# A change to a kernel

A Trainium2 kernel in raw Bass. Each change is traced through the code before it is run; then its result is given, and at the end why.

## The inputs

From the reference program:

~~~python
D_MODEL = 1024
BATCH = 1
SEQ = 2048
DEPTH = 1
D_MIX = D_MODEL
HEAD_DIM = 64
W_A = D_MIX // 4
W_B = D_MIX // 4
W_C = D_MIX - W_A - W_B
N_HEADS_A = W_A // HEAD_DIM
N_Q_HEADS = W_C // HEAD_DIM
GQA_GROUP = 4
N_KV_HEADS = N_Q_HEADS // GQA_GROUP
KV_W = N_KV_HEADS * HEAD_DIM
CHUNK = 128
CONV_WIDTH = 31
CONV_PAD = CONV_WIDTH // 2
WINDOW = 128
BLOCK = 128
N_BUCKETS = 32
MAX_DISTANCE = 128
LN_EPS = 1e-5
NEG_INF = -1e30
DEEPNORM_ALPHA = (2 * DEPTH) ** 0.25
DEEPNORM_BETA = (8 * DEPTH) ** -0.25
SPLITS = (W_A, W_A, W_A,
          W_B, W_B, W_B,
          W_C, KV_W, KV_W, W_C)
D_IN = 3 * W_A + 3 * W_B + 2 * W_C + 2 * KV_W
ATTN_WIDTH = 3 * D_MODEL // 4
N_ATTN_HEADS = ATTN_WIDTH // HEAD_DIM
CONV_WIDTH_2 = D_MODEL - ATTN_WIDTH
MIX_WIDTH = ATTN_WIDTH + CONV_WIDTH_2
IN_WIDTH = 4 * ATTN_WIDTH + 4 * CONV_WIDTH_2
CONV_K = 3
DILATED_PATTERNS = ((128, 1), (512, 4), (2048, 16))
ROPE_THETA = 10000.0
NORM_EPS = 1e-6
_drawn_inputs = setup_inputs
def setup_inputs(seed=0):
    out = dict(first_inputs(seed))
    for name, value in second_inputs(seed + 1).items():
        if name != "x":
            out[name + "_2"] = value
    return out
def setup_inputs(seed=0):
    import zlib
    import numpy as np
    out = dict(_drawn_inputs(seed))
    spreads = {}
    factors = {'gmlp_ln_g': 7.308,
     'gmlp_ln_b': 8.0,
     'b_spatial': 3.601,
     'conv_b': 8.0,
     'conv_ln_g': 6.17,
     'conv_ln_b': 8.0,
     'attn_sink': 64.0,
     'rel_bias': 3.238,
     'norm_pre_g_2': 3.735,
     'norm_post_g_2': 46.444}
    for name, (base, spread) in spreads.items():
        noise = np.random.default_rng([zlib.crc32(name.encode()), seed]).standard_normal(out[name].shape)
        drawn = base * np.exp(spread * noise) if base else spread * noise
        out[name] = __import__('jax').numpy.asarray(drawn.astype(out[name].dtype))
    for name, factor in factors.items():
        out[name] = (out[name] * factor).astype(out[name].dtype)
    return out
~~~

## The kernel

This version passes the check below. Parts that the changes do not touch are left out, as marked.

~~~python
import concourse.bass as bass
from concourse import mybir
F32 = mybir.dt.float32
FR = mybir.dt.float32r
FH = mybir.dt.float16
BF = mybir.dt.bfloat16
ALU = mybir.AluOpType
ACT = mybir.ActivationFunctionType
S, D = 2048, 1024
NT = S // 128
NEG = -1e30
LN_EPS = 1e-5
RMS_EPS = 1e-6
DEEPNORM = 2 ** 0.25
PATTERNS = (1, 4, 16)
PSCALE = 1024.0
# ... lines 17 to 35 left out
    def wait(self, *after):
        for sem, n in flat(after):
            if self.seen.get(sem, 0) < n:
                self.seen[sem] = n
                self.eng.wait_ge(sem.h, n)
    def do(self, fn, *after, sem=None, by=1):
        self.wait(*after)
        ins = fn(self.eng)
        if sem is None:
            return None
        ins.then_inc(sem.h, by)
        return sem.bump(by)
class Ring:
    def __init__(self, bufs, sems=None):
        self.bufs, self.sems = bufs, sems
        self.free = [[] for _ in bufs]
        self.i = -1
    def take(self):
        self.i = (self.i + 1) % len(self.bufs)
        free, self.free[self.i] = self.free[self.i], []
        return self.i, self.bufs[self.i], free
def two_block_program(nc, A, out, ctx, stack):
    pe, act, dve, pool, sp = (Queue(e) for e in (nc.tensor, nc.scalar, nc.vector, nc.gpsimd, nc.sync))
    queues = (pe, act, dve, pool, sp)
    sems = []
# ... lines 61 to 66 left out
    def f(ap):
        return ap.bitcast(F32)
    p_tr, p_mm, p_s, p_pt, p_o = (sem("pe_" + n) for n in ("tr", "mm", "s", "pt", "o"))
    a_ev, a_hi, a_ex, a_pt = (sem("act_" + n) for n in ("ev", "hi", "ex", "pt"))
    d_st, d_ev, d_lo, d_mx, d_nm, d_pt, d_cv = (sem("dve_" + n) for n in ("st", "ev", "lo", "mx", "nm", "pt", "cv"))
    g_pw, g_w, g_el = (sem("pool_" + n) for n in ("pw", "w", "el"))
    m_const = sem("dma_const")
    slot_sems = {}
    def slots(name, n):
        if name not in slot_sems:
            slot_sems[name] = [sem(f"dma_{name}{i}") for i in range(n)]
        return slot_sems[name]
    marked = {}
    def phase_end():
        new = [(s, s.n) for s in sems if s.n > marked.get(s, 0)]
# ... lines 82 to 85 left out
    def sb(name, shape, dt=F32, scope=ctx):
        return scope.enter_context(nc.sbuf_tensor(name, shape, dt))
    banks = [ctx.enter_context(nc.psum_tensor(f"bank{i}", [128, 512], F32)) for i in range(8)]
    bank_free = [[] for _ in range(8)]
# ... lines 90 to 92 left out
        def take(self):
            self.i = (self.i + 1) % len(self.ids)
            b = self.ids[self.i]
            free, bank_free[b] = bank_free[b], []
            return b, banks[b], free
    def copy_hi(q):
        return (lambda e, o, i: e.activation(o, i, ACT.Copy)) if q is act else (lambda e, o, i: e.tensor_copy(o, i))
    ident = sb("ident", [128, 128])
    sink = sb("sink", [128, 8])
# ... lines 102 to 113 left out
    for dst, src in (
        (ident[:], A["c_ident"]),
        (sink[:], A["attn_sink"].partition_broadcast(128).rearrange("p a h -> p (a h)")),
        (gT[:], A["ln_in_g"].rearrange("(t p) -> p t", p=128)),
        (bT[:], A["ln_in_b"].rearrange("(t p) -> p t", p=128)),
        (g2T[:], A["norm_pre_g_2"].rearrange("(t p) -> p t", p=128)),
# ... lines 120 to 191 left out
        def __init__(self, tag, scope, w, n=2, width=256):
# ... lines 193 to 196 left out
        def load(self, cols, hi=None, lo=None):
            i, raw, free = self.raw.take()
            at = 0
            for c, n in cols:
                t = sp.do(lambda e, raw=raw, at=at, c=c, n=n: e.dma_start(raw[:, :, at:at + n], self.w[:, :, c:c + n]),
                          free, sem=self.raw.sems[i], by=16)
                at += n
            j = None
            hfree = []
            if hi is None:
                j, hb, hfree = self.hi.take()
                hi, lo = hb[:], self.lo[j][:]
            t_h = pool.do(lambda e, raw=raw, hi=hi: e.tensor_copy(hi, raw[:]), t, hfree, sem=g_w)
            t_l = pool.do(lambda e, raw=raw, hi=hi, lo=lo: e.tensor_tensor(lo, raw[:], f(hi), ALU.subtract), t_h, sem=g_w)
            self.raw.free[i] = [t_l]
            return j, hi, lo, t_l
# ... lines 213 to 221 left out
    class Dense:
        def __init__(self, weights, xh, xl, bk):
            self.w, self.xh, self.xl, self.bk, self.loaded = weights, xh, xl, bk, []
        def load(self, chunk):
            self.loaded.append((chunk, self.w.load(chunk[0])))
        def group(self, chunk, w, g, ready=None):
            (cols, kind, evacuate), (j, wh, wl, t_w) = chunk, w
            xh, xl = self.xh, self.xl
            pe.wait(t_w, ready)
            steps = {"f": ("f0", "f1"), "n": ("n0", "n1"), "fv": ("f0", "v")}[kind]
            for step in steps:
                b, bank, bfree = self.bk.take()
                pe.wait(bfree)
                if step[0] == "f":
                    u = int(step[1])
                    fs, ss = slice(128 * u, 128 * u + 128), slice(512 * g, 512 * g + 512)
                    t = products(bank[:], lambda k: (wh[:, k, fs], wl[:, k, fs]), lambda k: (xh[:, k, ss], xl[:, k, ss]), 8, p_mm)
                    i = 4 * u + g
                elif step[0] == "n":
                    i = 2 * g + int(step[1])
                    for u in range(2):
                        ss = slice(256 * i + 128 * u, 256 * i + 128 * u + 128)
                        t = products(bank[:, 256 * u:256 * u + 256], lambda k: (xh[:, k, ss], xl[:, k, ss]),
                                     lambda k: (wh[:, k, :], wl[:, k, :]), 8, p_mm)
                else:
                    i = 4 + g
                    for u in range(4):
                        ss = slice(512 * g + 128 * u, 512 * g + 128 * u + 128)
                        t = products(bank[:, 128 * u:128 * u + 128], lambda k: (xh[:, k, ss], xl[:, k, ss]),
                                     lambda k: (wh[:, k, 128:256], wl[:, k, 128:256]), 8, p_mm)
                bank_free[b] = flat_list(evacuate(bank, i, t))
                self.w.hi.free[j] = [t]
        def run(self, chunks, then=None):
# ... lines 255 to 257 left out
            for n, c in enumerate(chunks):
                if n + 1 < len(order):
                    self.load(order[n + 1])
                chunk, w = self.loaded.pop(0)
# ... lines 262 to 264 left out
        def run_with_norm(self, norm, first, then):
            for c in first:
                self.load(c)
            norm.scale(0)
            for g in range(4):
# ... lines 270 to 279 stand in the diff
        def __init__(self, tag, scope, n=3, t=2):
            self.f = Ring([sb(f"{tag}s{i}", [128, 512], scope=scope) for i in range(n)], slots("sf", 4))
            self.h = Ring([sb(f"{tag}sh{i}", [128, 512], FR, scope=scope) for i in range(2)], slots("sh", 2))
            self.l = Ring([sb(f"{tag}sl{i}", [128, 512], FR, scope=scope) for i in range(2)], slots("sl", 2))
            self.t = Ring([sb(f"{tag}st{i}", [128, 512], scope=scope) for i in range(t)])
        def store(self, ring, i, buf, dst, src, after):
            t = sp.do(lambda e: e.dma_start(dst, src), after, sem=ring.sems[i], by=16)
# ... lines 287 to 289 left out
        def plain(self, dst_of, func, scale=1.0):
            def evacuate(bank, i, t):
                j, buf, free = self.f.take()
# ... lines 293 to 297 left out
        def silu2(self, dst_of):
            def evacuate(bank, i, t):
# ... lines 300 to 302 left out
                t2 = dve.do(lambda e: e.scalar_tensor_tensor(buf[:], tb[:], 1.0, bank[:], ALU.add, ALU.mult), t1, free, sem=d_ev)
# ... lines 304 to 308 left out
        def split(self, src, scale, t, hi_dst, lo_dst, shape=None):
# ... lines 310 to 344 left out
    qh, ql = scratch("qh", [512, S]), scratch("ql", [512, S])
    kh, kl = scratch("kh", [128, S]), scratch("kl", [128, S])
# ... lines 347 to 398 left out
                        t1 = act.do(lambda e: e.activation(ain[:, cols], bank[:], ACT.Copy, scale=0.5), t, conv_state["free"], sem=a_ev)
# ... lines 400 to 439 left out
    with stack() as s1:
# ... lines 441 to 458 left out
                def load(i, dst, src):
                    return sp.do(lambda e: e.dma_start(dst, src), sem=ld[i], by=16)
# ... lines 461 to 528 left out
        with stack() as sc:
            bias = sb("bias", [128, 8, 384], scope=sc)
            with stack() as s2:
# ... lines 532 to 544 left out
                t5 = dve.do(lambda e, bank=bank: e.tensor_tensor(tt[:], bank[0:8, :], mrow[:], ALU.add), t4, t3, sem=d_ev)
                bank_free[b] = [t5]
                t6 = sp.do(lambda e: e.dma_start(toep, tt[:]), t5, sem=ld[3], by=16)
                for h in range(8):
                    src = bass.AP(toep.tensor, h * 512, [[1, 128], [1, 384]])
                    t7 = sp.do(lambda e, src=src, h=h: e.dma_start(brev[:, h, :], src), t6, sem=ld[4], by=16)
                for h in range(8):
                    b, bank, bfree = bk.take()
                    t8 = pe.do(lambda e, h=h, bank=bank: e.matmul(bank[:, 0:384], flip[:], brev[:, h, :], start=True, stop=True), bfree, t7, t_fl, sem=p_mm)
                    t9 = act.do(lambda e, h=h, bank=bank: e.activation(bias[:, h, :], bank[:, 0:384], ACT.Copy, scale=-1.0), t8, sem=a_ev)
                    bank_free[b] = [t9]
                phase_end()
            kT = [sb(f"kT{n}", [128, S], FR, scope=sc) for n in ("A", "B", "l")]
# ... lines 558 to 569 stand in the diff
            t_k = sp.do(lambda e: e.dma_start(f(kT[2][:]), kl), sem=ld[0], by=16)
# ... lines 571 to 642 stand in the diff
                                                      m_[:, 3, :].unsqueeze(2).to_broadcast([128, 8, 64]), ALU.mult), t4, t, sem=d_ev)
                bank_free[b] = [t5]
                mx.free[qs["mxi"]] = [t5]
                i, g, gfree = qs["gate"]
# ... lines 647 to 683 stand in the diff
            wl_ = sb(f"{tag}L", [128, 8, D], FR, scope=scope)
            raw = Ring([sb(f"{tag}R{i}", [128, 8, 256], scope=scope) for i in range(2)], slots("w", 2))
            wv = w.rearrange("(t p) n -> p t n", p=128)
            toks = []
            for c in range(4):
                i, r, free = raw.take()
                cs = slice(256 * c, 256 * c + 256)
                t = sp.do(lambda e, r=r, cs=cs: e.dma_start(r[:], wv[:, :, cs]), free, sem=raw.sems[i], by=16)
                t1 = act.do(lambda e, r=r, cs=cs: e.activation(wh_[:, :, cs], r[:], ACT.Copy), t, sem=a_hi)
                t2 = dve.do(lambda e, r=r, cs=cs: e.tensor_tensor(wl_[:, :, cs], r[:], f(wh_[:, :, cs]), ALU.subtract), t1, sem=d_lo)
# ... lines 694 to 745 left out
                    t_n = pool.do(lambda e, xb=xb: e.tensor_tensor(xb[:], xb[:], bc["pb"][:], ALU.add), t_n, sem=g_el)
# ... lines 747 to 751 left out
    k2h, k2l = scratch("k2h", [768, S]), scratch("k2l", [768, S])
    v23 = scratch("v23", [S, 12 * 192], BF)
    sg2 = scratch("sg2", [S, 768])
    c2h, c2l = scratch("c2h", [256, S]), scratch("c2l", [256, S])
    part = [[scratch(f"part{i}_{j}", [S, 132]) for j in range(6)] for i in range(3)]
    y2 = scratch("y2", [S, 768])
    with stack() as sc:
# ... lines 759 to 773 left out
        with stack() as s2:
            stg = Stage("s2", s2, n=0)
            cosT = sb("cosT", [128, S], scope=s2)
# ... lines 777 to 780 left out
            t_cs = sp.do(lambda e: e.dma_start(cosT[:], A["c_cos"]), sem=ld[0], by=16)
            t_cs = sp.do(lambda e: e.dma_start(sinT[:], A["c_sin"]), sem=ld[0], by=16)
            rbk = Banks([6, 7])
            rope_todo = []
            def rope_flush():
                while rope_todo:
                    (k, qb, t1, dh, dl, r, c) = rope_todo.pop(0)
                    rb, rbank, rfree = rbk.take()
                    t2 = pe.do(lambda e: e.matmul(rbank[:], rotm[:], qb[:], start=True, stop=True), t1, rfree, t_rot, sem=p_mm)
# ... lines 790 to 796 stand in the diff
            def rope_evac(dh, dl, r0, scale):
                def evacuate(bank, i, t):
                    r, c = r0 + 128 * (i // 4), 512 * (i % 4)
                    rope_flush()
                    k, qb, qfree = qf.take()
                    t1 = act.do(lambda e: e.activation(qb[:], bank[:], ACT.Copy, scale=scale), t, qfree, sem=a_ev)
# ... lines 803 to 815 left out
        with stack() as s2:
# ... lines 817 to 822 left out
            def hc_chunk(c):
                state = {}
                def evacuate(bank, i, t):
# ... lines 826 to 829 left out
                        state[i] = act.do(lambda e: e.activation(uin[:, cols], bank[:], ACT.Copy), t, cs["free"], sem=a_ev)
                        return state[i]
                    t2 = dve.do(lambda e: e.tensor_tensor(uin[:, cols], bank[:], uin[:, cols], ALU.mult), t, state[i - 4], sem=d_cv)
# ... lines 833 to 841 left out
            def bg_chunk(c):
                state = {}
                def evacuate(bank, i, t):
# ... lines 845 to 850 left out
                    t1 = act.do(lambda e: e.activation(tb[:], bank[:], ACT.Tanh, scale=0.5), t, tfree, sem=a_ev)
                    t2 = dve.do(lambda e: e.scalar_tensor_tensor(tb[:], tb[:], 1.0, bank[:], ALU.add, ALU.mult), t1, sem=d_cv)
                    t3 = dve.do(lambda e: e.scalar_tensor_tensor(tb[:], tb[:], 0.5, acc[:, cols], ALU.mult, ALU.mult), t2, state[i - 4], sem=d_cv)
                    t4 = stg.split(tb[:], 1.0, t3, c2h[128 * c:128 * c + 128, cols], c2l[128 * c:128 * c + 128, cols])
# ... lines 855 to 858 left out
            gates = [([(G2 + 256 * c, 256)], "n", stg.silu2(nat(sg2, 256 * c))) for c in range(3)]
            chunks = [hc0, ([(B2, 128), (GC2, 128)], "f", bg_chunk(0)), gates[0],
                      ([(H2 + 128, 128), (C2 + 128, 128)], "f", hc_chunk(1)), ([(B2 + 128, 128), (GC2 + 128, 128)], "f", bg_chunk(1)),
                      *gates[1:]]
            mm.run(chunks)
            phase_end()
    with stack() as sc:
# ... lines 866 to 877 stand in the diff
        t_mask = sp.do(lambda e: e.dma_start(mask2[:], A["c_mask2"]), sem=ld[0], by=16)
        yo = slots("yo", 1)
        sbk, tbk, obk = Banks([0, 1, 2, 3]), Banks([4, 5]), Banks([6, 7])
        def load_pair(j):
            i, buf, free = qk.take()
            for hh in range(2):
                rows = slice(128 * j + 64 * hh, 128 * j + 64 * hh + 64)
                for r in range(2):
                    half = slice(64 * r, 64 * r + 64)
                    sp.do(lambda e: e.dma_start(f(buf[hh][half, :]), (q2h, q2l)[hh ^ r][rows, :]), free, sem=qk.sems[i], by=16)
                    sp.do(lambda e: e.dma_start(f(buf[2 + hh][half, :]), k2h[rows, :]), sem=qk.sems[i], by=16)
            t = sp.do(lambda e: e.dma_start(f(buf[4][:]), k2l[128 * j:128 * j + 128, :]), sem=qk.sems[i], by=16)
            return (i, buf, t)
        def rows_of(x, d, c, n):
            nb = NT // d
            v = x.rearrange("(b p r) c -> r p b c", p=128, r=d)
            if d == 16:
                yield slice(0, 16), x.rearrange("(p r) c -> p r c", r=16)[:, :, c:c + n]
            else:
                for r in range(d):
                    yield slice(r * nb, r * nb + nb), v[r][:, :, c:c + n]
        def load_values(j, d):
            i, buf, free = vr.take()
            for gs, view in rows_of(v23, d, 384 * j, 384):
                t = sp.do(lambda e: e.dma_start(buf[:, gs, :], view), free, sem=vr.sems[i], by=16)
            return (i, buf, t)
        def scores2(un):
            j, d, g, pair, val, o = un
            nb = NT // d
            r, b = g // nb, g % nb
            nk = 2 if b else 1
            w = 128 * nk
# ... lines 910 to 967 stand in the diff
                    pc = slice(w * hh + 128 * c, w * hh + 128 * c + 128)
                    for m, (a, part_) in enumerate(((ph, 0), (ph, 1), (ph, 2), (pl, 0), (pl, 1))):
                        vc = slice(192 * hh + 64 * part_, 192 * hh + 64 * part_ + 64)
                        first, last = c == 0 and m == 0, c == nk - 1 and m == 4
                        t = pe.do(lambda e: e.matmul(dst, a[:, pc], vt[:, v0 + c, vc], start=first, stop=last), sem=p_o if last and hh else None)
            pth.free[i] = [t]
            if g % 4 == 3:
                t5 = act.do(lambda e, buf=o["buf"]: e.activation(buf[:, g - 3:g + 1, 0:128], bank[:].rearrange("p (g c) -> p g c", g=4), ACT.Copy),
                            t, o["free"], sem=a_ev)
                bank_free[bnk] = [t5]
            if g == 15:
# ... lines 979 to 1046 stand in the diff
            oi, obuf, ofree = ob.take()
# ... lines 1048 to 1063 stand in the diff
        yn = Ring([sb(f"yn{i}", [128, 4, 768], scope=sc) for i in range(2)], slots("yn", 2))
        yt2 = Ring([[sb(f"y2t{n}{i}", [128, 8, 512], FR, scope=sc) for n in "hl"] for i in range(2)], slots("y2", 2))
        pg = sb("pg2", [128, D], scope=sc)
        xr = Ring([sb(f"x2r{i}", [128, D], scope=sc) for i in range(2)], slots("xr", 2))
        yo_ = Ring([sb(f"yo{i}", [128, D], scope=sc) for i in range(2)], slots("out", 2))
# ... lines 1069 to 1072 left out
        def turn(g):
            i, yb, free = yn.take()
            t_y = sp.do(lambda e: e.dma_start(yb[:], y2[512 * g:512 * g + 512, :].rearrange("(t p) c -> p t c", p=128)), free, sem=yn.sems[i], by=16)
# ... lines 1076 to 1079 left out
            for k in range(6):
# ... lines 1081 to 1086 left out
                t2 = dve.do(lambda e, k=k, bank=bank: e.tensor_tensor(ytl[:, k, :], bank[:], f(yth[:, k, :]), ALU.subtract), t1, sem=d_lo)
# ... lines 1088 to 1166 left out
~~~

## The check

Each version is built for the chip and then run in the instruction-level simulator with its race detector on. The run must end, and the outputs must be finite and agree with the reference within bounds. A version can fail by a data race, a semaphore race, a deadlock, NaN or inf, wrong values, a read of memory that it has not written, or a refusal by the build. The simulator fills memory that was never written with NaN and refuses most reads of bytes that still belong to an earlier tile.

## Change 1, to the kernel above

~~~diff
--- before.py
+++ after.py
@@ -270,10 +270,12 @@
                 t = norm.turn(g, self.bk)
                 if g < 3:
                     norm.scale(g + 1)
-                for chunk, w in self.loaded[:2]:
-                    self.group(chunk, w, g, t)
+                pair = self.loaded[:2]
+                self.group(*pair[0], g, t)
+                if g == 3:
+                    self.load(then)
+                self.group(*pair[1], g, t)
             self.loaded = self.loaded[2:]
-            self.load(then)
     def flat_list(x):
         return list(flat(x if isinstance(x, list) else [x]))
     class Stage:
@@ -558,12 +560,12 @@
             vt = sb("vt", [128, NT, 2 * 192], BF, scope=sc)
             nsink = sb("nsink", [128, 8], scope=sc)
             qring = Ring([[sb(f"qT{n}{i}", [128, 4, 512], FR, scope=sc) for n in "AB"] for i in range(2)], slots("q", 2))
-            gring = Ring([sb(f"cg{i}", [128, 512], scope=sc) for i in range(2)], slots("cg", 2))
-            smr = Ring([sb(f"sm{i}", [128, 384], scope=sc) for i in range(4)])
-            pr = Ring([sb(f"pr{i}", [128, 384], scope=sc) for i in range(4)])
+            gring = Ring([sb(f"cg{i}", [128, 512], scope=sc) for i in range(3)], slots("cg", 3))
+            smr = Ring([sb(f"sm{i}", [128, 384], scope=sc) for i in range(3)])
+            pr = Ring([sb(f"pr{i}", [128, 384], scope=sc) for i in range(5)])
             pth = Ring([sb(f"pth{i}", [128, 384], FH, scope=sc) for i in range(4)])
             ptl = [sb(f"ptl{i}", [128, 384], FH, scope=sc) for i in range(4)]
-            mx = Ring([sb(f"mx{i}", [128, 5, 8], scope=sc) for i in range(2)])
+            mx = Ring([sb(f"mx{i}", [128, 5, 8], scope=sc) for i in range(3)])
             for g in range(2):
                 for r in range(2):
                     sp.do(lambda e: e.dma_start(f(kT[g][64 * r:64 * r + 64, :]), kh[64 * g:64 * g + 64, :]), sem=ld[0], by=16)
@@ -571,72 +573,75 @@
             t_v = sp.do(lambda e: e.dma_start(vt[:], v3.rearrange("(t p) c -> p t c", p=128)), sem=ld[1], by=16)
             t_ns = dve.do(lambda e: e.tensor_scalar(nsink[:], sink[:], -1.0, None, ALU.mult), sem=d_nm)
             sbk, tbk, obk = Banks([0, 1, 2, 3]), Banks([4, 5]), Banks([6, 7])
-            pend = []
-            qs = None
-            def scores(n, j, qs):
+            def scores(n, h, qs):
                 lo_t, hi_t = max(n - 1, 0), min(n + 2, NT)
                 w = 128 * (hi_t - lo_t)
                 off = 128 * (lo_t - n + 1)
-                qq, t_q = qs["buf"], qs["t"]
-                bs_ = [sbk.take() for _ in range(2)]
-                pe.wait(t_q, t_k, bs_[0][2], bs_[1][2])
+                hh, j = h // 4, h % 4
+                q, pp = qs["buf"][hh], slice(64 * hh, 64 * hh + 64)
+                b, bank, bfree = sbk.take()
+                pe.wait(qs["t"], t_k, bfree)
                 qc, kc = slice(128 * (n % 4), 128 * (n % 4) + 128), slice(128 * lo_t, 128 * lo_t + w)
-                ts = []
-                for hh in range(2):
-                    pp, bank = slice(64 * hh, 64 * hh + 64), bs_[hh][1]
-                    pe.do(lambda e: e.matmul(bank[:, 0:w], qq[hh][:, j, qc], kT[hh][:, kc], start=True, stop=False))
-                    ts.append(pe.do(lambda e: e.matmul(bank[:, 0:w], qq[hh][pp, j, qc], kT[2][pp, kc], start=False, stop=True), sem=p_s))
-                qs["last"] = ts[1]
+                pe.do(lambda e: e.matmul(bank[:, 0:w], q[:, j, qc], kT[hh][:, kc], start=True, stop=False))
+                t = pe.do(lambda e: e.matmul(bank[:, 0:w], q[pp, j, qc], kT[2][pp, kc], start=False, stop=True), sem=p_s)
+                qs["last"] = t
                 m_ = qs["mx"]
-                out_ = []
-                for hh in range(2):
-                    h = j + 4 * hh
-                    b, bank, _ = bs_[hh]
-                    i, sm, free = smr.take()
-                    t2 = dve.do(lambda e: e.tensor_tensor_reduce(
-                        sm[:, 0:w], bank[:, 0:w], bias[:, h, off:off + w], 1.0, nsink[:, h:h + 1], ALU.add, ALU.min, m_[:, 0, h:h + 1]),
-                        ts[hh], t_ns, free, qs["mxfree"], sem=d_mx)
-                    bank_free[b] = [t2]
-                    k, pb, pfree = pr.take()
-                    t4 = act.do(lambda e: e.activation(
-                        pb[:, 0:w], sm[:, 0:w], ACT.Exp, bias=m_[:, 0, h:h + 1], scale=-1.0, accum_out=m_[:, 2, h:h + 1]),
-                        t2, pfree, qs["mxfree"], sem=a_ex)
-                    smr.free[i] = [t4]
-                    out_.append((n, h, lo_t, hi_t, w, k, pb, t4, qs))
-                return out_
-            def weigh(n, h, lo_t, hi_t, w, k, pb, t4, qs):
+                i, sm, free = smr.take()
+                t2 = dve.do(lambda e: e.tensor_tensor_reduce(
+                    sm[:, 0:w], bank[:, 0:w], bias[:, h, off:off + w], 1.0, nsink[:, h:h + 1], ALU.add, ALU.min, m_[:, 0, h:h + 1]),
+                    t, t_ns, free, qs["mxfree"], sem=d_mx)
+                bank_free[b] = [t2]
+                return {"n": n, "h": h, "t0": lo_t, "nk": hi_t - lo_t, "w": w, "qs": qs, "sm": (i, sm), "t_sm": t2}
+            def exps(u):
+                w, h, qs, (i, sm) = u["w"], u["h"], u["qs"], u["sm"]
+                m_ = qs["mx"]
+                k, pb, pfree = pr.take()
+                t = act.do(lambda e: e.activation(
+                    pb[:, 0:w], sm[:, 0:w], ACT.Exp, bias=m_[:, 0, h:h + 1], scale=-1.0, accum_out=m_[:, 2, h:h + 1]),
+                    u["t_sm"], pfree, qs["mxfree"], sem=a_ex)
+                smr.free[i] = [t]
+                u["p"], u["t_p"] = (k, pb), t
+                if h == 7:
+                    qs["t_ex"] = t
+                    t1 = dve.do(lambda e: e.tensor_tensor(m_[:, 3, :], sink[:], m_[:, 0, :], ALU.add), u["t_sm"], sem=d_nm)
+                    qs["t_sink"] = act.do(lambda e: e.activation(m_[:, 4, :], m_[:, 3, :], ACT.Exp), t1, sem=a_ev)
+            def turn1(u):
+                w, (k, pb) = u["w"], u["p"]
                 b, bank, bfree = tbk.take()
-                pe.wait(bfree, t4)
-                for c in range(hi_t - lo_t):
-                    t = pe.do(lambda e, c=c, bank=bank: e.transpose(bank[:, 128 * c:128 * c + 128], pb[:, 128 * c:128 * c + 128], ident[:]),
-                              sem=p_pt if c == hi_t - lo_t - 1 else None)
+                pe.wait(bfree, u["t_p"])
+                for c in range(u["nk"]):
+                    t = pe.do(lambda e: e.transpose(bank[:, 128 * c:128 * c + 128], pb[:, 128 * c:128 * c + 128], ident[:]),
+                              sem=p_pt if c == u["nk"] - 1 else None)
                 pr.free[k] = [t]
                 i, ph, pfree = pth.take()
+                u["t_h"] = act.do(lambda e: e.activation(ph[:, 0:w], bank[:, 0:w], ACT.Copy, scale=PSCALE), t, pfree, sem=a_pt)
+                u["ph"], u["tb"] = (i, ph), (b, bank)
+            def rest1(u):
+                w, (i, ph), (b, bank) = u["w"], u["ph"], u["tb"]
                 pl = ptl[i]
-                t1 = act.do(lambda e: e.activation(ph[:, 0:w], bank[:, 0:w], ACT.Copy, scale=PSCALE), t, pfree, sem=a_pt)
-                t2 = dve.do(lambda e: e.scalar_tensor_tensor(pl[:, 0:w], bank[:, 0:w], PSCALE, ph[:, 0:w], ALU.mult, ALU.subtract), t1, sem=d_pt)
-                bank_free[b] = [t2]
-                return (n, h, lo_t, hi_t, i, ph, pl, t1, t2, qs)
-            def gather(n, h, lo_t, hi_t, i, ph, pl, t1, t2, qs):
+                u["t_l"] = dve.do(lambda e: e.scalar_tensor_tensor(pl[:, 0:w], bank[:, 0:w], PSCALE, ph[:, 0:w], ALU.mult, ALU.subtract),
+                                  u["t_h"], sem=d_pt)
+                bank_free[b] = [u["t_l"]]
+            def gather(u):
+                h, qs, (i, ph) = u["h"], u["qs"], u["ph"]
+                pl = ptl[i]
+                if h == 0:
+                    qs["obank"] = obk.take()
                 dst = qs["obank"][1][:, 64 * h:64 * h + 64]
-                pe.wait(t1, t2, t_v, qs["obank"][2])
-                for c in range(hi_t - lo_t):
+                pe.wait(u["t_h"], u["t_l"], t_v, qs["obank"][2])
+                for c in range(u["nk"]):
                     pc = slice(128 * c, 128 * c + 128)
                     for m, (a, part) in enumerate(((ph, 0), (ph, 1), (ph, 2), (pl, 0), (pl, 1))):
                         v0 = 192 * (h // 4) + 64 * part
-                        last = c == hi_t - lo_t - 1 and m == 4
-                        t = pe.do(lambda e: e.matmul(dst, a[:, pc], vt[:, lo_t + c, v0:v0 + 64], start=(c == 0 and m == 0), stop=last),
+                        last = c == u["nk"] - 1 and m == 4
+                        t = pe.do(lambda e: e.matmul(dst, a[:, pc], vt[:, u["t0"] + c, v0:v0 + 64], start=(c == 0 and m == 0), stop=last),
                                   sem=p_o if last else None)
                 pth.free[i] = [t]
-                qs["heads"] += 1
-                if qs["heads"] == 8:
-                    finish(n, t, qs)
+                if h == 7:
+                    finish(u["n"], t, qs)
             def finish(n, t, qs):
                 m_, b, bank = qs["mx"], *qs["obank"][:2]
-                t_ex = (a_ex, qs["ex"])
-                t1 = dve.do(lambda e: e.tensor_tensor(m_[:, 3, :], sink[:], m_[:, 0, :], ALU.add), sem=d_nm)
-                t2 = act.do(lambda e: e.activation(m_[:, 4, :], m_[:, 3, :], ACT.Exp), t1, sem=a_ev)
-                t3 = dve.do(lambda e: e.tensor_tensor(m_[:, 2, :], m_[:, 2, :], m_[:, 4, :], ALU.add), t2, t_ex, sem=d_nm)
+                t3 = dve.do(lambda e: e.tensor_tensor(m_[:, 2, :], m_[:, 2, :], m_[:, 4, :], ALU.add), qs["t_sink"], qs["t_ex"], sem=d_nm)
                 t4 = dve.do(lambda e: e.reciprocal(m_[:, 3, :], m_[:, 2, :]), t3, sem=d_nm)
                 yv = Y[:, n, 512:1024].rearrange("p (h d) -> p h d", h=8)
                 t5 = dve.do(lambda e: e.tensor_tensor(yv, bank[:].rearrange("p (h d) -> p h d", h=8),
@@ -647,37 +652,44 @@
                 t6 = dve.do(lambda e: e.scalar_tensor_tensor(Y[:, n, 512:1024], Y[:, n, 512:1024], 0.5 / PSCALE, g[:], ALU.mult, ALU.mult),
                             t5, qs["t_gate"], sem=d_ev)
                 gring.free[i] = [t6]
-            stage1, stage2 = [], []
+            flight = []
             def step(new):
-                nonlocal stage1, stage2
-                for u_ in stage2:
-                    gather(*u_)
-                stage2 = [weigh(*u_) for u_ in stage1]
-                stage1 = new
-            qbuf = None
+                flight.insert(0, scores(*new) if new else None)
+                old = flight[3] if len(flight) > 3 else None
+                if old:
+                    turn1(old)
+                if flight[0]:
+                    exps(flight[0])
+                if old:
+                    rest1(old)
+                if len(flight) > 5:
+                    done = flight.pop()
+                    if done:
+                        gather(done)
+            def load_queries(g):
+                i, buf, free = qring.take()
+                cols = slice(512 * g, 512 * g + 512)
+                for hh in range(2):
+                    for r in range(2):
+                        src = (qh, ql)[hh ^ r][:, cols].rearrange("(j h p) s -> h p j s", h=2, p=64)[hh]
+                        t_q = sp.do(lambda e: e.dma_start(f(buf[hh][64 * r:64 * r + 64, :, :]), src), free, sem=qring.sems[i], by=16)
+                return (i, buf, t_q)
+            next_q = load_queries(0)
             for n in range(NT):
                 if n % 4 == 0:
-                    if qbuf is not None:
-                        qring.free[qbuf[0]] = [last_s]
-                    i, buf, free = qring.take()
-                    cols = slice(512 * (n // 4), 512 * (n // 4) + 512)
-                    for hh in range(2):
-                        for r in range(2):
-                            src = (qh, ql)[hh ^ r][:, cols].rearrange("(j h p) s -> h p j s", h=2, p=64)[hh]
-                            t_q = sp.do(lambda e: e.dma_start(f(buf[hh][64 * r:64 * r + 64, :, :]), src), free, sem=qring.sems[i], by=16)
-                    qbuf = (i, buf, t_q)
+                    qbuf = next_q
+                if n % 4 == 1 and n < 13:
+                    next_q = load_queries(n // 4 + 1)
                 mi, m_, mfree = mx.take()
                 gi = gring.take()
                 t_gate = sp.do(lambda e, n=n, g=gi[1]: e.dma_start(g[:], scg[128 * n:128 * n + 128, :]), gi[2], sem=gring.sems[gi[0]], by=16)
-                qs = {"buf": qbuf[1], "t": qbuf[2], "mx": m_, "mxi": mi, "mxfree": mfree, "gate": gi, "t_gate": t_gate,
-                      "obank": obk.take(), "heads": 0}
-                for j in range(4):
-                    new = scores(n, j, qs)
-                    qs["ex"] = a_ex.n
-                    step(new)
-                last_s = qs["last"]
-            step([])
-            step([])
+                qs = {"buf": qbuf[1], "t": qbuf[2], "mx": m_, "mxi": mi, "mxfree": mfree, "gate": gi, "t_gate": t_gate}
+                for h in range(8):
+                    step((n, h, qs))
+                if n % 4 == 3:
+                    qring.free[qbuf[0]] = [qs["last"]]
+            for _ in range(5):
+                step(None)
             phase_end()
         def split_weights(tag, scope, w):
             wh_ = sb(f"{tag}H", [128, 8, D], FR, scope=scope)
@@ -790,7 +802,7 @@
                     m, tb, tfree = stg.t.take()
                     t3 = dve.do(lambda e: e.tensor_tensor(tb[:], rbank[:], sinT[:, c:c + 512], ALU.mult), t2, tfree, t_cs, sem=d_ev)
                     bank_free[rb] = [t3]
-                    t4 = pool.do(lambda e: e.tensor_tensor(qb[:], qb[:], cosT[:, c:c + 512], ALU.mult), t2, t_cs, sem=g_el)
+                    t4 = dve.do(lambda e: e.tensor_tensor(qb[:], qb[:], cosT[:, c:c + 512], ALU.mult), t2, t_cs, sem=d_ev)
                     t5 = dve.do(lambda e: e.tensor_tensor(qb[:], qb[:], tb[:], ALU.add), t3, t4, sem=d_ev)
                     stg.t.free[m] = [t5]
                     qf.free[k] = [stg.split(qb[:], 1.0, t5, dh[r:r + 128, c:c + 512], dl[r:r + 128, c:c + 512])]
@@ -866,12 +878,12 @@
         qk = Ring([[sb(f"qk{n}{i}", [128, S], FR, scope=sc) for n in ("qA", "qB", "kA", "kB", "kl")] for i in range(2)], slots("qk", 2))
         vr = Ring([sb(f"v2{i}", [128, 16, 384], BF, scope=sc) for i in range(2)], slots("v2", 2))
         ob = Ring([sb(f"ob{i}", [128, 16, 132], scope=sc) for i in range(2)], slots("ob", 2))
-        smr = Ring([sb(f"s2m{i}", [128, 256], scope=sc) for i in range(4)])
-        pr = Ring([sb(f"p2r{i}", [128, 2, 256], scope=sc) for i in range(2)])
-        pth = Ring([sb(f"p2h{i}", [128, 512], FH, scope=sc) for i in range(2)])
-        ptl = [sb(f"p2l{i}", [128, 512], FH, scope=sc) for i in range(2)]
-        cm = Ring([sb("cm", [128, 8, 3, 132], scope=sc)], slots("cm", 1))
-        gt = Ring([sb("gt", [128, 8, 128], scope=sc)], slots("gt", 1))
+        smr = Ring([sb(f"s2m{i}", [128, 2, 256], scope=sc) for i in range(3)])
+        pr = Ring([sb(f"p2r{i}", [128, 2, 256], scope=sc) for i in range(5)])
+        pth = Ring([sb(f"p2h{i}", [128, 512], FH, scope=sc) for i in range(4)])
+        ptl = [sb(f"p2l{i}", [128, 512], FH, scope=sc) for i in range(4)]
+        cm = Ring([sb(f"cm{i}", [128, 8, 3, 132], scope=sc) for i in range(2)], slots("cm", 2))
+        gt = Ring([sb(f"gt{i}", [128, 8, 128], scope=sc) for i in range(2)], slots("gt", 2))
         sm4 = sb("sm4", [128, 4, 8, 2], scope=sc)
         ct = sb("ct", [128, 3, 8, 2], scope=sc)
         mask2 = sb("mask2", [128, 256], scope=sc)
@@ -910,58 +922,60 @@
             qi, buf, t_q = pair
             q0, k0 = r + d * 128 * b, r + d * 128 * (b - nk + 1)
             qc, kc = slice(q0, q0 + d * 127 + 1, d), slice(k0, k0 + d * (w - 1) + 1, d)
-            bs_ = [sbk.take() for _ in range(2)]
-            pe.wait(t_q, bs_[0][2], bs_[1][2])
-            ts = []
+            bnk, bank, bfree = sbk.take()
+            pe.wait(t_q, bfree)
             for hh in range(2):
-                pp, bank = slice(64 * hh, 64 * hh + 64), bs_[hh][1]
-                pe.do(lambda e: e.matmul(bank[:, 0:w], buf[hh][:, qc], buf[2 + hh][:, kc], start=True, stop=False))
-                ts.append(pe.do(lambda e: e.matmul(bank[:, 0:w], buf[hh][pp, qc], buf[4][pp, kc], start=False, stop=True), sem=p_s))
-            o["last_s"] = ts[1]
-            t2s = []
-            sms = []
+                pp, dst = slice(64 * hh, 64 * hh + 64), bank[:, 256 * hh:256 * hh + w]
+                pe.do(lambda e: e.matmul(dst, buf[hh][:, qc], buf[2 + hh][:, kc], start=True, stop=False))
+                t = pe.do(lambda e: e.matmul(dst, buf[hh][pp, qc], buf[4][pp, kc], start=False, stop=True), sem=p_s if hh else None)
+            o["last_s"] = t
+            i, sm, free = smr.take()
             for hh in range(2):
-                bnk, bank, _ = bs_[hh]
-                i, sm, free = smr.take()
                 t2 = dve.do(lambda e: e.tensor_tensor_reduce(
-                    sm[:, 0:w], bank[:, 0:w], mask2[:, 256 - w:256], 1.0, -NEG, ALU.add, ALU.min, o["buf"][:, g, 128 + hh:129 + hh]),
-                    ts[hh], free, o["free"], t_mask, sem=d_mx)
-                bank_free[bnk] = [t2]
-                t2s.append(t2)
-                sms.append((i, sm))
+                    sm[:, hh, 0:w], bank[:, 256 * hh:256 * hh + w], mask2[:, 256 - w:256], 1.0, -NEG, ALU.add, ALU.min,
+                    o["buf"][:, g, 128 + hh:129 + hh]), t, free, o["free"], t_mask, sem=d_mx)
+            bank_free[bnk] = [t2]
+            return {"un": un, "nk": nk, "w": w, "sm": (i, sm), "t_sm": t2}
+        def exps2(u):
+            g, o = u["un"][2], u["un"][5]
+            i, sm = u["sm"]
             k, pb, pfree = pr.take()
+            w = u["w"]
             for hh in range(2):
-                i, sm = sms[hh]
-                t4 = act.do(lambda e: e.activation(
-                    pb[:, hh, 0:w], sm[:, 0:w], ACT.Exp, bias=o["buf"][:, g, 128 + hh:129 + hh], scale=-1.0,
-                    accum_out=o["buf"][:, g, 130 + hh:131 + hh]),
-                    t2s[hh], pfree, o["free"], sem=a_ex)
-                smr.free[i] = [t4]
-            return (un, nk, w, k, pb, t4)
-        def weigh2(un, nk, w, k, pb, t4):
+                t = act.do(lambda e: e.activation(
+                    pb[:, hh, 0:w], sm[:, hh, 0:w], ACT.Exp, bias=o["buf"][:, g, 128 + hh:129 + hh], scale=-1.0,
+                    accum_out=o["buf"][:, g, 130 + hh:131 + hh]), u["t_sm"], pfree, o["free"], sem=a_ex)
+            smr.free[i] = [t]
+            u["p"], u["t_p"] = (k, pb), t
+        def turn2(u):
+            nk, w = u["nk"], u["w"]
+            k, pb = u["p"]
             b, bank, bfree = tbk.take()
-            pe.wait(bfree, t4)
+            pe.wait(bfree, u["t_p"])
             for hh in range(2):
                 for c in range(nk):
-                    t = pe.do(lambda e, c=c, hh=hh: e.transpose(bank[:, w * hh + 128 * c:w * hh + 128 * c + 128],
-                                                               pb[:, hh, 128 * c:128 * c + 128], ident[:]),
+                    t = pe.do(lambda e: e.transpose(bank[:, w * hh + 128 * c:w * hh + 128 * c + 128], pb[:, hh, 128 * c:128 * c + 128], ident[:]),
                               sem=p_pt if (hh, c) == (1, nk - 1) else None)
             pr.free[k] = [t]
             i, ph, pfree = pth.take()
+            u["t_h"] = act.do(lambda e: e.activation(ph[:, 0:2 * w], bank[:, 0:2 * w], ACT.Copy, scale=PSCALE), t, pfree, sem=a_pt)
+            u["ph"], u["tb"] = (i, ph), (b, bank)
+        def rest2(u):
+            w, (i, ph), (b, bank) = u["w"], u["ph"], u["tb"]
             pl = ptl[i]
-            t1 = act.do(lambda e: e.activation(ph[:, 0:2 * w], bank[:, 0:2 * w], ACT.Copy, scale=PSCALE), t, pfree, sem=a_pt)
-            t2 = dve.do(lambda e: e.scalar_tensor_tensor(pl[:, 0:2 * w], bank[:, 0:2 * w], PSCALE, ph[:, 0:2 * w], ALU.mult, ALU.subtract), t1, sem=d_pt)
-            bank_free[b] = [t2]
-            return (un, nk, w, i, ph, pl, t2)
-        def gather2(un, nk, w, i, ph, pl, t2):
-            j, d, g, pair, val, o = un
+            u["t_l"] = dve.do(lambda e: e.scalar_tensor_tensor(pl[:, 0:2 * w], bank[:, 0:2 * w], PSCALE, ph[:, 0:2 * w], ALU.mult, ALU.subtract),
+                              u["t_h"], sem=d_pt)
+            bank_free[b] = [u["t_l"]]
+        def gather2(u):
+            j, d, g, pair, val, o = u["un"]
+            nk, w, (i, ph) = u["nk"], u["w"], u["ph"]
+            pl = ptl[i]
             vi, vt, t_v = val
-            b0 = (g % (NT // d)) - nk + 1
-            v0 = (g // (NT // d)) * (NT // d) + b0
+            v0 = (g // (NT // d)) * (NT // d) + (g % (NT // d)) - nk + 1
             if g % 4 == 0:
                 o["obank"] = obk.take()
             bnk, bank, bfree = o["obank"]
-            pe.wait(t2, t_v, bfree)
+            pe.wait(u["t_h"], u["t_l"], t_v, bfree)
             for hh in range(2):
                 dst = bank[:, 128 * (g % 4) + 64 * hh:128 * (g % 4) + 64 * hh + 64]
                 for c in range(nk):
@@ -979,68 +993,83 @@
                 vr.free[vi] = [t]
                 toks = []
                 for gs, view in rows_of(part[PATTERNS.index(d)][j], d, 0, 132):
-                    toks.append(sp.do(lambda e, gs=gs, view=view, buf=o["buf"]: e.dma_start(view, buf[:, gs, :]), t5, (d_mx, d_mx.n), (a_ex, a_ex.n),
-                                      sem=ob.sems[o["i"]], by=16))
+                    toks.append(sp.do(lambda e: e.dma_start(view, o["buf"][:, gs, :]), t5, (d_mx, d_mx.n), (a_ex, a_ex.n), sem=ob.sems[o["i"]], by=16))
                 ob.free[o["i"]] = [toks[-1]]
                 pair_done[j].append(toks[-1])
                 if d == 16:
                     qk.free[pair[0]] = [o["last_s"]]
-                    combine(j)
+                    combining.extend([combine(j, 0), combine(j, 1)])
         pair_done = [[] for _ in range(6)]
-        def combine(j):
-            for half in range(2):
-                combine_half(j, half)
-        def combine_half(j, half):
-            if True:
-                i, c, free = cm.take()
-                rows = slice(1024 * half, 1024 * half + 1024)
-                for n in range(3):
-                    t_c = sp.do(lambda e, n=n: e.dma_start(c[:, :, n, :], part[n][j][rows, :].rearrange("(t p) c -> p t c", p=128)),
-                                free, pair_done[j], sem=cm.sems[i], by=16)
-                k, g, gfree = gt.take()
-                t_g = sp.do(lambda e: e.dma_start(g[:], sg2[rows, 128 * j:128 * j + 128].rearrange("(t p) c -> p t c", p=128)),
-                            gfree, sem=gt.sems[k], by=16)
-                m = [c[:, :, n, 128:130] for n in range(3)]
-                den = [c[:, :, n, 130:132] for n in range(3)]
-                M, E = sm4[:, 3], [sm4[:, n] for n in range(3)]
-                t = dve.do(lambda e: e.tensor_tensor(M, m[0], m[1], ALU.min), t_c, combine_free, sem=d_st)
-                t = dve.do(lambda e: e.tensor_tensor(M, M, m[2], ALU.min), t, sem=d_st)
-                for n in range(3):
-                    t1 = dve.do(lambda e, n=n: e.tensor_tensor(E[n], M, m[n], ALU.subtract), t, sem=d_st)
-                t = act.do(lambda e: e.activation(sm4[:, 0:3], sm4[:, 0:3], ACT.Exp), t1, sem=a_ev)
-                for n in range(3):
-                    t1 = dve.do(lambda e, n=n: e.tensor_tensor(ct[:, n], E[n], den[n], ALU.mult), t, combine_free, sem=d_st)
-                t = dve.do(lambda e: e.tensor_tensor(M, ct[:, 0], ct[:, 1], ALU.add), t1, sem=d_st)
-                t = dve.do(lambda e: e.tensor_tensor(M, M, ct[:, 2], ALU.add), t, sem=d_st)
-                t = dve.do(lambda e: e.reciprocal(M, M), t, sem=d_st)
-                for n in range(3):
-                    t1 = dve.do(lambda e, n=n: e.tensor_tensor(ct[:, n], E[n], M, ALU.mult), t, sem=d_st)
-                tm = []
-                for n in range(3):
-                    N = c[:, :, n, 0:128].rearrange("p t (h d) -> p t h d", h=2)
-                    for hh in range(2):
-                        tm.append(pool.do(lambda e, N=N, n=n, hh=hh: e.tensor_tensor(
-                            N[:, :, hh, :], N[:, :, hh, :], ct[:, n, :, hh:hh + 1].to_broadcast([128, 8, 64]), ALU.mult), t1, sem=g_el))
-                O = [c[:, :, n, 0:128] for n in range(3)]
-                t = pool.do(lambda e: e.tensor_tensor(O[0], O[0], O[1], ALU.add), tm, sem=g_el)
-                t = pool.do(lambda e: e.tensor_tensor(O[0], O[0], O[2], ALU.add), t, sem=g_el)
-                t = dve.do(lambda e: e.scalar_tensor_tensor(g[:], O[0], 0.5 / PSCALE, g[:], ALU.mult, ALU.mult), t, t_g, sem=d_ev)
-                combine_free[:] = [t, tm]
-                cm.free[i] = [t]
-                gt.free[k] = [sp.do(lambda e: e.dma_start(y2[rows, 128 * j:128 * j + 128].rearrange("(t p) c -> p t c", p=128), g[:]),
-                                    t, sem=yo[0], by=16)]
+        combining = []
+        def combine(j, half):
+            i, c, free = cm.take()
+            rows = slice(1024 * half, 1024 * half + 1024)
+            for n in range(3):
+                t_c = sp.do(lambda e: e.dma_start(c[:, :, n, :], part[n][j][rows, :].rearrange("(t p) c -> p t c", p=128)),
+                            free, pair_done[j], sem=cm.sems[i], by=16)
+            k, g, gfree = gt.take()
+            t_g = sp.do(lambda e: e.dma_start(g[:], sg2[rows, 128 * j:128 * j + 128].rearrange("(t p) c -> p t c", p=128)),
+                        gfree, sem=gt.sems[k], by=16)
+            m = [c[:, :, n, 128:130] for n in range(3)]
+            den = [c[:, :, n, 130:132] for n in range(3)]
+            M, E = sm4[:, 3], [sm4[:, n] for n in range(3)]
+            for _ in range(4):
+                yield
+            t = dve.do(lambda e: e.tensor_tensor(M, m[0], m[1], ALU.min), t_c, combine_free, sem=d_st)
+            t = dve.do(lambda e: e.tensor_tensor(M, M, m[2], ALU.min), t, sem=d_st)
+            for n in range(3):
+                t1 = dve.do(lambda e: e.tensor_tensor(E[n], M, m[n], ALU.subtract), t, sem=d_st)
+            yield
+            t = act.do(lambda e: e.activation(sm4[:, 0:3], sm4[:, 0:3], ACT.Exp), t1, sem=a_ev)
+            yield
+            for n in range(3):
+                t1 = dve.do(lambda e: e.tensor_tensor(ct[:, n], E[n], den[n], ALU.mult), t, combine_free, sem=d_st)
+            t = dve.do(lambda e: e.tensor_tensor(M, ct[:, 0], ct[:, 1], ALU.add), t1, sem=d_st)
+            t = dve.do(lambda e: e.tensor_tensor(M, M, ct[:, 2], ALU.add), t, sem=d_st)
+            t = dve.do(lambda e: e.reciprocal(M, M), t, sem=d_st)
+            t = dve.do(lambda e: e.tensor_scalar(M, M, 0.5 / PSCALE, None, ALU.mult), t, sem=d_st)
+            for n in range(3):
+                t1 = dve.do(lambda e: e.tensor_tensor(ct[:, n], E[n], M, ALU.mult), t, sem=d_st)
+            yield
+            tm = []
+            for n in range(3):
+                N = c[:, :, n, 0:128].rearrange("p t (h d) -> p t h d", h=2)
+                for hh in range(2):
+                    tm.append(pool.do(lambda e: e.tensor_tensor(
+                        N[:, :, hh, :], N[:, :, hh, :], ct[:, n, :, hh:hh + 1].to_broadcast([128, 8, 64]), ALU.mult), t1, sem=g_el))
+            O = [c[:, :, n, 0:128] for n in range(3)]
+            t = pool.do(lambda e: e.tensor_tensor(O[0], O[0], O[1], ALU.add), tm, sem=g_el)
+            t = pool.do(lambda e: e.tensor_tensor(O[0], O[0], O[2], ALU.add), t, sem=g_el)
+            t = pool.do(lambda e: e.tensor_tensor(g[:], O[0], g[:], ALU.mult), t, t_g, sem=g_el)
+            combine_free[:] = [t]
+            cm.free[i] = [t]
+            for _ in range(8):
+                yield
+            gt.free[k] = [sp.do(lambda e: e.dma_start(y2[rows, 128 * j:128 * j + 128].rearrange("(t p) c -> p t c", p=128), g[:]),
+                                t, sem=yo[0], by=16)]
         combine_free = []
-        units = []
-        for j in range(6):
-            for d in PATTERNS:
-                units.append((j, d))
-        st1, st2 = [], []
+        def combine_on():
+            if combining:
+                try:
+                    next(combining[0])
+                except StopIteration:
+                    combining.pop(0)
+        flight = []
         def step2(new):
-            nonlocal st1, st2
-            for u_ in st2:
-                gather2(*u_)
-            st2 = [weigh2(*u_) for u_ in st1]
-            st1 = new
+            flight.insert(0, scores2(new) if new else None)
+            old = flight[3] if len(flight) > 3 else None
+            if old:
+                turn2(old)
+            if flight[0]:
+                exps2(flight[0])
+            if old:
+                rest2(old)
+            if len(flight) > 5:
+                done = flight.pop()
+                if done:
+                    gather2(done)
+            combine_on()
+        units = [(j, d) for j in range(6) for d in PATTERNS]
         pair = load_pair(0)
         val = load_values(0, 1)
         for n, (j, d) in enumerate(units):
@@ -1048,16 +1077,18 @@
             o = {"i": oi, "buf": obuf, "free": ofree}
             nxt = None
             for g in range(16):
-                step2([scores2((j, d, g, pair, val, o))])
-                if g == 3 and n + 1 < len(units):
+                step2((j, d, g, pair, val, o))
+                if g == 6 and n + 1 < len(units):
                     nxt = load_values(*units[n + 1])
-                if g == 3 and d == 1 and j + 1 < 6:
+                if g == 6 and d == 1 and j + 1 < 6:
                     next_pair = load_pair(j + 1)
             val = nxt
             if d == 16 and j + 1 < 6:
                 pair = next_pair
-        step2([])
-        step2([])
+        for _ in range(5):
+            step2(None)
+        while combining:
+            combine_on()
         phase_end()
     with stack() as sc:
         wh_, wl_, t_w = split_weights("wp", sc, A["w_out_2"])
~~~

### Trace

1. Hunks in order.
 - `run_with_norm`: `self.load(then)` moves between the two groups of `g == 3`; touches the `hi` and `raw` weight rings.
 - First attention, rings: `cg` 3, `sm` 3, `pr` 5, `mx` 3.
 - First attention, body: one head per step, split into `scores`, `exps`, `turn1`, `rest1`, `gather`; banks 0-3, 4-5, 6-7; `finish` loses its sink exponent to `exps`.
 - First attention, driver: `flight` list, `load_queries` prefetch.
 - Rope: the cosine product moves from `pool`/`g_el` to `dve`/`d_ev`.
 - Second attention, rings: `s2m` 3 of two heads, `p2r` 5, `p2h`/`p2l` 4, `cm` 2, `gt` 2, with slot semaphores for `cm` and `gt`.
 - Second attention, body: both heads' scores in one bank, staged as above; `combine` becomes a generator advanced by `combine_on`; last multiply on `pool`; store with `sem=yo[0]`.
 - Driver: loads at `g == 6`, five drain steps.

2. `run_with_norm`. With two chunks in `first` and two `hi` slots, `load(then)` takes slot 0. Is its free token present? `self.group(*pair[0], g, t)` at g=3 ends in `self.w.hi.free[j] = [t]`, so the pool copy waits for the last matmul that reads slot 0. `pair[1]` uses slot 1, and `self.loaded[2:]` leaves `then`. Clean.

3. First attention, ring reuse. Unit u is scored and exponentiated at step u, turned and finished at u+3, gathered at u+5, because the pop happens at length 6.
 - `smr`: holder u-3, freed by `exps` at step u-3.
 - `pr`: holder u-5, freed by `turn1` at step u-2.
 - `pth` for unit u-3: holder u-7, gathered at step u-2.
 - `tbk`: holder u-5, freed by `rest1` at step u-2.
 - `sbk`: holder u-4, freed at step u-4.
 Every free list is filled before its `take`. At step 0 the new rings start on empty lists; steps 128 to 132 gather units 123 to 127, so nothing is stranded.

4. Can the queues block one another? At step u PE runs scores(u), transposes(u-3), products(u-5). ACT runs the copy for u-3, then exp(u). DVE runs reduce(u), then the residue of u-3. Transposes(u-3) need exp(u-3), queued three steps earlier; no wait refers to something later in a queue it depends on.

5. The statistics buffer. Who orders `m_[:, 3, :]` and `m_[:, 4, :]`? At h=7 DVE waits `u["t_sm"]`, the eighth `d_mx` of the block, and writes row 3; ACT waits `t1` and writes row 4. `finish` waits `qs["t_sink"], qs["t_ex"]` before adding, and the reciprocal rewrites row 3 after `t3`, hence after ACT's read. Reuse by block n+3 waits `mxfree`, the `t5` of block n. The three-slot ring is released at step 8n+12, before 8n+24.

6. Query prefetch. Loads fall at n=1, 5, 9 for groups 1, 2, 3. At n=5 slot 0 is taken, and `qring.free[qbuf[0]] = [qs["last"]]` ran at n=3. `obank` is taken at head 0 and reused two blocks later, after `bank_free[b] = [t5]`. Heads are accumulated one after another in that bank; a later `start=True` clears bits and not data, as the Trainium skill's PSUM page states, so finished heads survive.

7. Rope. `t4` on DVE waits `t2`, which covers the matmul's read of `qb` and, through PE's wait on `t1`, ACT's write. `t5` waits both `t3` and `t4`. It is ordered by tokens, and a tensor product of two SBUF operands is legal on DVE.

8. `scores2`. Head 0 occupies columns 0 to w-1, head 1 columns 256 to 256+w-1, with w at most 256, so 512 fp32 fit the bank. Head 0's group is closed before head 1's `start=True`. Only the last matmul increments `p_s`; both reductions wait on that `t`, so DVE never reads while PE writes the bank.

9. Second attention, reuse. The step distances repeat step 3. `vr`: the holder, unit n-1, is released by its g=15 gather at step 16n+4, and the load comes at g=6, after it. `qk` for pair j-1 is released at g=4 of (j,1), also before the load. `ob` is released at 16n-12, before its take at 16n.

10. Space: the printed second-phase tiles add to 182,976 bytes per partition (qk 81,920; vr 24,576; ob 16,896; smr 6,144; pr 10,240; pth and ptl 8,192; cm 25,344; gt 8,192; small ones 1,472). About 30,000 of the 208 KiB remain for outer tiles, whose declarations are left out. The printed ones are small.

11. `combine` arithmetic and chain. Scaling `M` by `0.5 / PSCALE` gives the old factor. `combine_free[:] = [t]` drops `tm`, but the pool adds waited on `tm`, so `t` implies it. Halves run strictly in turn through `combining[0]`; each needs 16 advances, 32 per pair against 48 steps. The gate multiply waits `t_g`. The values are right if the tokens are.

12. The store token. Does one semaphore `yo[0]` still serve? `yo = slots("yo", 1)` is unchanged, while `gt` has two buffers.
 - Half (0,0): `gt` slot 0, store raises `yo` to 16; `gt.free[0]` = (yo, 16).
 - Half (0,1): slot 1 with an empty free list; its gate load has no wait on `yo`. Its store waits only for the pool `t` and raises `yo` toward 32.
 - Half (1,0): slot 0 again, so SP waits `yo >= 16`, with both stores issued.
 Formerly the single `gt` buffer made each gate load wait for the preceding store, so only one store was ever outstanding.

13. Does anything else order store 0 before store 1? The DMAs between them carry `cm`, `gt`, `v2` and `ob` semaphores; none waits for `yo`. The SP queue gives issue order. The Trainium skill's DMA page says completion is not FIFO per issuing engine, and that two DMAs in flight on one semaphore let a wait for the earlier count be met by partial increments of both. So, unless something else orders store 0 before store 1, `yo >= 16` can be met by a mixture. The pattern repeats: half (1,1) waits 32 with store (1,0) already issued.

14. Other shared DMA semaphores: `cm.sems[i]`, `vr.sems[i]` and `qk.sems[i]` are waited only at the total of their batch, and the next batch starts after consumers have waited. `ob.sems` counts are waited before reuse, and the second half's wait on `pair_done[j]` was already passed by the first half. Only `yo` has a wait at a partial total.

15. Weighing. Step 12 is likely structural: program order alone leaves two increments of one semaphore unordered before an intermediate wait, whatever the transfers' timing. No printed line shows a deadlock, wrong value or unwritten read. The doubt is whether the detector reports a wait whose earlier store will usually have landed long before. The forecast is a semaphore race on `yo`.

Verdict before the run: it fails with a semaphore race (chance of passing: 14 in 100).

### Result

The version failed with a data race.

~~~text
PsumBankConflict: PSUM bank conflict (core 0): PE WRITE(bank0) and the earlier PE WRITE(bank0) both use PSUM bank 0, partitions 0-31, and nothing orders them: the earlier instruction is PE instruction #11511 and engine PE is only synchronized with PE instructions through #11509. PSUM collision: two Tensor Engine matmuls from different row tiles (stationary operands at SBUF partitions 0 and 64, tiling mode 64x128) write the same PSUM bank quadrant (partitions 0-127 and 0-127) without ordering. The PE array runs different row tiles of one tiling mode concurrently; on trn2 this is NRT error 1004 (PSUM_COLLISION) at 4 or more fp32 columns per matmul and silently wrong sums at 1-2 columns.
Prior Instruction I-18785 :  PE Matmult out=[dt.float32@bank0_set:[[512, 128], [1, 128]]] in=[dt.float32r@qkkl0_set:[[2048, 64], [1, 128]], dt.float32r@qkqA0_set:[[2048, 64], [1, 128]]] start_tensor_calc=False stop_tensor_calc=True tile_size=(64, 128) tile_position=(0, 0) 
Current Instruction I-18787 :  PE Matmult out=[dt.float32@bank0_set+256:[[512, 128], [1, 128]]] in=[dt.float32r@qkkl0_set+131072:[[2048, 64], [1, 128]], dt.float32r@qkqB0_set+131072:[[2048, 64], [1, 128]]] start_tensor_calc=False stop_tensor_calc=True tile_size=(64, 128) tile_position=(64, 0)  update:S[pe_s]++1
~~~

## Trying a fix

The message names two PE writes to bank 0: I-18785 (#11511), `kl` with `qA` at row tile (0, 0), and I-18787, `kl` with `qB` at (64, 0). They are the closing matmuls of both heads in `scores2`. The change put both heads in one bank through `bank[:, 256 * hh:256 * hh + w]`; two banks kept the row tiles apart before. Step 8 checked columns and DVE only. The repair here completes head 0's closing matmul before head 1's. Incrementing `p_s` on both and waiting between them keeps the shared bank, which two banks would undo. In the first attention neighbouring heads take different score banks, and PE waits for `bfree` before a bank's next head. The patch also changes the count of step 12: the `y2` store gets `gt.sems[k]`, so two slots' stores no longer share `yo[0]`.

~~~diff
--- before.py
+++ after.py
@@ -928,5 +928,5 @@
                 pp, dst = slice(64 * hh, 64 * hh + 64), bank[:, 256 * hh:256 * hh + w]
                 pe.do(lambda e: e.matmul(dst, buf[hh][:, qc], buf[2 + hh][:, kc], start=True, stop=False))
-                t = pe.do(lambda e: e.matmul(dst, buf[hh][pp, qc], buf[4][pp, kc], start=False, stop=True), sem=p_s if hh else None)
+                t = pe.do(lambda e: e.matmul(dst, buf[hh][pp, qc], buf[4][pp, kc], start=False, stop=True), [t] if hh else [], sem=p_s)
             o["last_s"] = t
             i, sm, free = smr.take()
@@ -1047,5 +1047,5 @@
                 yield
             gt.free[k] = [sp.do(lambda e: e.dma_start(y2[rows, 128 * j:128 * j + 128].rearrange("(t p) c -> p t c", p=128), g[:]),
-                                t, sem=yo[0], by=16)]
+                                t, sem=gt.sems[k], by=16)]
         combine_free = []
         def combine_on():
~~~

PE waits for head 0's counted completion before the row-64 tile, and DVE waits for the second count. The awaited matmul is earlier in PE's queue, so no deadlock follows. Each `gt` store follows the pool's wait on its gate load, and the next load waits for that store, so the shared slot semaphore is ordered. No space is added. The rest of the second attention and its late combine have not yet been exercised, which is the main risk. Chance of passing: 83 in 100.

The patched version passed the check.

The run confirms that the second attention passes with a wait on head 0's `p_s` before head 1's closing matmul; it was not run on a chip. That hunk cures the fault and gives up any overlap of the two short matmuls. The `gt.sems[k]` hunk is sound by the code, but was not tested alone, so no run shows that the check would report `yo[0]`. "Step 8 checked columns and DVE only" is false: it also checked the order of the groups.

## Why change 1 failed

The rule comes from the message, and the Trainium skill's PSUM page agrees: different row tiles of one tiling mode may run concurrently and must not write one bank quadrant unordered; disjoint columns do not help. The row tiles come from `pp` in `buf[hh][pp, qc]` and `buf[4][pp, kc]`. Before the change, `bs_ = [sbk.take() for _ in range(2)]` protected these lines.

On a chip (not run) the page measures error 1004 at 4 or more columns, and here there are 128. Head 1's full 128-row matmul is issued between the two, and whether that separates them on a chip is open.

The trace in hindsight. Step 8 went wrong. It went on from the bank's columns to "Head 0's group is closed before head 1's `start=True`", which treats PE issue order as enough. It never looked at `pp`, the slice that puts the two short matmuls on partitions 0-63 and 64-127.

The first attention keeps `pp` too, but puts one head's scores at a time in a bank, and PE waits for `bfree` before the next head uses it. Step 6's closing on the bits concerns the output bank, whose products `a[:, pc]` and `vt` contract all 128 partitions, so it was not the place of the fault.

Steps 12 and 13 made `yo` the deciding fault. The run stopped at a different one, so the forecast of a semaphore race on `yo` was wrong as to the result. By the code, the second store's increments are not ordered after the wait for 16. Within one ring the gate load's later write comes after the first store's earlier read. The patched version gives each `gt` slot its own count.

Step 14's "Only `yo` has a wait at a partial total" is false. Within a pair, d = 1 and d = 16 share an `ob` slot, and `pair_done[j]` still holds the count of d = 1 when the stores of d = 16 are issued. That wait is safe, because the later stores are ordered after the earlier ones through `ob.free`. The 182,976 bytes recount correctly.

To carry over. When a change packs the outputs of several matmuls into one PSUM bank, check the partitions each operand starts at: matmuls from different row tiles of one tiling mode must not write one bank quadrant without an explicit order, even at disjoint columns. Separate banks also keep them apart.
